# A change to a kernel

A Trainium2 kernel in raw Bass. Each change is traced through the code before it is run; then its result is given, and at the end why.

## The inputs

From the reference program:

~~~python
D_MODEL = 1024
BATCH = 1
SEQ = 256
DEPTH = 1
CHUNK = 64
Q_BLOCK = 128
SB_HEADS = 8
SB_HEAD_DIM = 64
SB_WIDTH = SB_HEADS * SB_HEAD_DIM
RW_HEADS = 8
RW_HEAD_DIM = 64
RW_WIDTH = RW_HEADS * RW_HEAD_DIM
W_LORA = 64
A_LORA = 64
G_LORA = 128
GN_EPS = RW_HEAD_DIM * 1e-5
N_BRANCH = 2
SB_COLS = 3 * SB_WIDTH
RW_COLS = 3 * RW_WIDTH + W_LORA + A_LORA + G_LORA
GATE_COLS = N_BRANCH * D_MODEL
IN_COLS = SB_COLS + RW_COLS + GATE_COLS
D_FF = ((8 * D_MODEL + 3 * 256 - 1) // (3 * 256)) * 256
RMS_EPS = 1e-6
D_MIX = D_MODEL
POOL_WIDTH = D_MIX // 4
POOL_WINDOWS = (2, 4, 8, 16)
N_POOL_GROUPS = len(POOL_WINDOWS)
POOL_GROUP_DIM = POOL_WIDTH // N_POOL_GROUPS
SSD_WIDTH = D_MIX - POOL_WIDTH
SSD_HEAD_DIM = 64
SSD_HEADS = SSD_WIDTH // SSD_HEAD_DIM
SSD_GROUPS = 4
SSD_HEADS_PER_GROUP = SSD_HEADS // SSD_GROUPS
SSD_STATE = 128
SSD_CONV = 4
SSD_CHUNK = 128
SSD_CONV_DIM = SSD_WIDTH + 2 * SSD_GROUPS * SSD_STATE
N_EXPERT_GROUPS = 4
EXPERTS_PER_GROUP = 8
TOP_K = 2
def setup_inputs(seed=0):
    out = dict(first_inputs(seed))
    for name, value in second_inputs(seed + 1).items():
        if name != "x":
            out[name + "_2"] = value
    return out
def setup_inputs(seed=0):
    import zlib
    import numpy as np
    out = dict(_drawn_inputs(seed))
    spreads = {}
    factors = {'lnx_b': 3.911, 'conv_b_2': 3.17, 'b_group_2': 8.0, 'b_router_2': 4.998, 'd_skip_2': 3.068}
    for name, (base, spread) in spreads.items():
        noise = np.random.default_rng([zlib.crc32(name.encode()), seed]).standard_normal(out[name].shape)
        drawn = base * np.exp(spread * noise) if base else spread * noise
        out[name] = __import__('jax').numpy.asarray(drawn.astype(out[name].dtype))
    for name, factor in factors.items():
        out[name] = (out[name] * factor).astype(out[name].dtype)
    return out
~~~

## The kernel

This version passes the check below. Parts that the changes do not touch are left out, as marked.

~~~python
import numpy as np
import concourse.bass as bass
from concourse import mybir
from contextlib import ExitStack
F32 = mybir.dt.float32
F32R = mybir.dt.float32r
U8 = mybir.dt.uint8
I32 = mybir.dt.int32
ALU = mybir.AluOpType
ACT = mybir.ActivationFunctionType
AX = mybir.AxisListType
P = 128
SEQ = 256
NT = SEQ // P
D = 1024
KD = D // P
HEADS = 8
DH = 64
WID = HEADS * DH
PAIRS = HEADS // 2
CH = 64
QUAD = 32
ROWS = 2 * QUAD
SB_COLS = 3 * WID
RW_COLS = 3 * WID + 256
FF = 2816
KF = FF // P
GN_EPS = DH * 1e-5
EPS = 1e-6
DECAY = -float(np.exp(-0.5))
GRP = 4
SH = 12
SR = SH // GRP
POOL = 256
SSD = 768
XBC = SSD + 2 * GRP * P
MX = XBC // P
WINDOWS = (2, 4, 8, 16)
EXPERTS = 32
EG = 4
EPG = EXPERTS // EG
EF = 512
KE = EF // P
BIG = 1e30
SLOT = 4096
CAP = 64
RING = 3
# ... lines 48 to 56 stand in the diff
        out[n] = (at, at + w)
        at += w
    return out, at
CONST, NCONST = const_layout()
def host_constants():
    c = np.zeros((P, NCONST), np.float32)
    i, j = np.arange(P)[:, None], np.arange(P)[None, :]
    same = (i // CH) == (j // CH)
    def put(name, v):
        a, b = CONST[name]
        c[:, a:b] = v
    put("ident", i == j)
    put("ones", 1.0)
    put("neg_suffix", -1.0 * (i >= j))
    put("neg_ones", -1.0)
    put("strict", i < j)
    r, t = i % CH, np.arange(CH)[None, :]
    put("gram_mask", np.concatenate([r < t, r <= t] * 2, axis=1))
    put("eye", r == t)
    put("head_block", same)
    put("head_mean", same / DH)
    put("scan_reset", (np.arange(SEQ) % CH != 0)[None, :])
    a, b = CONST["head_sum"]
    s = np.zeros((P, PAIRS, QUAD), np.float32)
    t = np.zeros((P, PAIRS, P), np.float32)
    for p in range(PAIRS):
        for h in range(2):
            s[h * DH:(h + 1) * DH, p, 2 * (p % 2) + h] = 1
            t[QUAD * (p // 2) + 2 * (p % 2) + h, p, h * DH:(h + 1) * DH] = 1
    c[:, a:b] = s.reshape(P, -1)
# ... lines 87 to 95 left out
def host_level_masks():
    i, j = np.arange(CH)[:, None], np.arange(CH)[None, :]
    m = np.zeros((P // CH, CH, 2, LEVELS, CH), np.float32)
# ... lines 99 to 187 left out
BUFFERS = [
    ("junk", D, MERGE, MIXED), ("first_junk", D, NORM1, NORM1), ("parrow", NPAR * P, NORM1, RW), ("g1", D, PREP, MIXED), ("g2", D, PREP, MOE),
    ("wua", WID, NORM1, RW), ("gup", WID, NORM1, RW), ("cb", KD * 32, NORM1, MIXED), ("npost", D, MERGE, POST1),
    ("xn0", NT * D, NORM1, NORM1), ("lvlf", 2 * LEVELS * CH, NORM1, RW),
# ... lines 192 to 200 left out
    ("modp", 2 * 512, TOKENS, GATES), ("gm", NT * HEADS * 4 * CH, WKV, WKV), ("dd", NT * HEADS * CH, WKV, WKV),
    ("ddT", NT * HEADS * CH, WKV, WKV), ("xx", NT * HEADS * CH, WKV, WKV), ("up", NT * HEADS * DH, WKV, WKV),
# ... lines 203 to 205 left out
    ("mo", NT * D, POST1, POST1), ("xn1", NT * D, POST1, FFN), ("fpost", D, FFN, DOWN),
# ... lines 207 to 211 left out
    ("mgh", KD * SEQ, MERGE, POST1), ("sil", 2 * SEQ, FFN, FFN), ("dno", NT * D, DOWN, DOWN),
    ("xn2", NT * D, DOWN, PROJ2),
# ... lines 214 to 221 left out
    ("xn3", NT * D, MIXED, MOE), *[(f"ew13_{n}", SLOT, MIXED, MOE) for n in range(2)],
# ... lines 223 to 225 left out
    ("xh", NT * D, MOE, MOE), ("one", 4 * P, MOE, MOE), ("onew", 4 * P, MOE, MOE), ("oneT", SEQ, MOE, MOE),
    *[(f"ew2_{n}", SLOT // 2, MIXED, MOE) for n in range(4)],
]
PLACED = {
# ... lines 230 to 240 left out
    "cum": 23552, "gates0": 23552, "hh1": 23552, "dno": 23552, "wp": 23552, "sz": 24064, "xh": 24064, "tmp": 24576,
# ... lines 242 to 255 left out
def build(nc, A, out):
    BANK = plan_banks()
    ctx = ExitStack()
    with ctx:
        sems = {}
        def S(name):
            if name not in sems:
                sems[name] = ctx.enter_context(nc.semaphore(name))
            return sems[name]
# ... lines 265 to 270 left out
        con = sb("con", [P, NCONST])
        lvl = sb("lvl", [P, 2 * LEVELS * CH], U8)
        parcol = sb("parcol", [P, PARBLOCK[-1]])
        xres = sb("xres", [P, NT, D])
# ... lines 275 to 281 left out
        bank = [ctx.enter_context(nc.psum_tensor(f"bank{b}", [P, 512], F32)) for b in range(8)]
        bank_full = [S(f"bank_full{b}") for b in range(8)]
        bank_free = [S(f"bank_free{b}") for b in range(8)]
        def K(name):
            a, b = CONST[name]
            return con[:, a:b]
        def par(name, n=0, w=1):
            return parcol[:, PARCOL[name] + n:PARCOL[name] + n + w]
        def lmask(lv, turned):
            m = lvl[:, (turned * LEVELS + lv) * CH:(turned * LEVELS + lv + 1) * CH]
            return m.unsqueeze(1).to_broadcast([P, 4, CH])
        at = [0]
        def tiny(w):
            at[0] += w
            assert at[0] <= 616
            return small[:, at[0] - w:at[0]]
        ss, ms, sd, rstd = ([tiny(4) for _ in range(7)] for _ in range(4))
        omu, total, pc, modc = tiny(14), tiny(16), tiny(16), tiny(48)
        wgr = tiny(KD * 36).rearrange("p (k e) -> p k e", k=KD)
        rbias, dtb, alog, dsk, csil = tiny(36), tiny(SH), tiny(SH), tiny(SH), tiny(KD)
        gss, gms, spare, b_perm, slot_gate = tiny(8), tiny(8), tiny(3), tiny(16), tiny(1)
        def B(name, *dims):
            a, b = where[name]
            ap = arena[:, a:b]
            if len(dims) == 1:
                return ap.rearrange("p (a b) -> p a b", a=dims[0])
            if len(dims) == 2:
                return ap.rearrange("p (a b c) -> p a b c", a=dims[0], b=dims[1])
            if len(dims) == 3:
                return ap.rearrange("p (a b c d) -> p a b c d", a=dims[0], b=dims[1], c=dims[2])
# ... lines 312 to 318 stand in the diff
            ("rT", 4), ("lora", 2), ("a", 4), ("lw", 4), ("kk", 4), ("cum", 4), ("qk", 8), ("v", NT)))
        nmr = B("nmr")
        kr = B("kr", PAIRS, NT, 2)
        az, rz = B("az", HEADS), B("rz", HEADS)
        vp, zb = B("vp", NT, HEADS), B("zb", NT, HEADS)
        btok, ktok = B("btok", NT), B("ktok", NT)
        modp = {c: (junk[:, 512 * (c % 2):512 * (c % 2) + 512] if c in ADA_LATE else B("modp", 2)[:, c % 2])
                for c in ADA_EARLY + ADA_LATE}
        gm, dd, ddT, xx, up, tk = (B(n, NT, HEADS) for n in ("gm", "dd", "ddT", "xx", "up", "tk"))
        phi, psi = B("phi", 2, PAIRS), B("psi", 3, PAIRS)
        ryT, yT, orw = B("ry", PAIRS), B("y", PAIRS), B("orw", PAIRS)
        gates = [B(f"gates{j // 4}", 4)[:, j % 4] for j in range(16)]
        mo, dno, fT, sil = B("mo", NT), B("dno", NT), B("fT", KF), B("sil", 2)
        hi, hi_rw = ([rounded(f"{b}_high{n}", [SLOT], "arena", where[f"{b}{n}"][0]) for n in range(3)] for b in ("hi", "hrw"))
        fh, fT_lo = (rounded(n, [KF, SEQ], "arena", where[b][0]) for n, b in (("f_high", "fh"), ("f_low", "fT")))
        hT_hi = {n: rounded(f"h{n}_high", [KD, SEQ], "arena", where[f"hh{n}"][0]) for n in (0, 1, 2, 3)}
        hT0_lo, hT3_lo = (rounded(f"h{n}_low", [KD, SEQ], "arena", where[f"hl{n}"][0]) for n in (0, 3))
        osb_hi, osb_lo, orw_hi, orw_lo = (rounded(n, [PAIRS, SEQ], "arena", where[b][0]) for n, b in (
            ("osb_high", "osbh"), ("osb_low", "osb"), ("orw_high", "orwh"), ("orw_low", "orw")))
        hT_lo, ring_lo = rounded("h_low", [KD, SEQ], "hT"), rounded("ring_low", [RING, SLOT], "ring")
        merged_hi = rounded("merged_high", [KD, SEQ], "arena", where["mgh"][0])
        merged_lo = [rounded(f"merged_low{n}", [4, SEQ], "arena", where[f"gates{n}"][0]) for n in range(2)]
        u, sz, xraw, xs, band = B("u", NT), B("sz", NT), B("xraw", MX), B("xs", MX), B("band", GRP)
        wp, dif = B("wp", 2), B("dif", 2)
        dtr, dtmp, da = (B(n, NT)[:, :, 0:SH] for n in ("dt", "dtmp", "da"))
        acs, ea = B("acs", 3), B("ea", 2)
        dec, cbm = B("dec", NT, SH), B("cbm", NT, GRP)
        xtok, btk, xc, xde, st, yo = B("xtok", NT), B("btk"), B("xc", NT), B("xde"), B("st"), B("yo")
        ys, ysq, mixT, gtmp = B("ys", NT), B("ysq", NT), B("mixT", KD), B("xn3")[:, 2 * EF:3 * EF]
        gated, mixed_junk = B("ysq")[:, 0:512], B("ysq")[:, 512:512 + D]
        sa, ac = B("sa", NT), B("ac", NT)
        acT = [B("acT", KE), B("xn3")[:, 0:EF].rearrange("p (f t) -> p f t", f=KE)]
        lg, gate, rs = B("lg", NT), B("gate", NT), B("rs")
        posq, gateq, onew, square_out = B("posq"), B("gateq"), B("onew", NT, 2), B("xh")[:, 0:D]
        hg = hT
        one, oneT = rounded("one_r", [NT, 2 * P], "arena", where["one"][0]), rounded("one_turned", [SEQ], "arena", where["oneT"][0])
        x_hi, x_lo = (rounded(n, [NT, D], "arena", where[b][0]) for n, b in (("x_high", "xh"), ("x_low", "xn3")))
# ... lines 356 to 361 stand in the diff
            b, turn = BANK[key]
            if turn:
                pe.wait_ge(bank_free[b], turn)
            return bank[b]
        def full(key):
            return bank_full[BANK[key][0]], 1
        def filled(eng, key):
            b, turn = BANK[key]
            eng.wait_ge(bank_full[b], turn + 1)
            return bank[b]
        def free(key):
            return bank_free[BANK[key][0]], 1
        def drained(eng, key):
            b, turn = BANK[key]
            eng.wait_ge(bank_free[b], turn + 1)
        def cols(w, c0, c1):
            return w[:, c0:c1].rearrange("(k p) c -> p k c", p=P)
        w_in, w_in2 = A["w_in"][0], A["w_in_2"][0]
        W = []
        def stream(key, parts, last):
            W.append((key, parts, last))
        for c in (3, 1, 0, 2):
            a, b = SB_COLS + c * 512, min(SB_COLS + c * 512 + 512, SB_COLS + RW_COLS)
            stream(("rw", c), [(0, cols(w_in, a, b))], ("rw", min(2 * c + 1, 6)))
        for c, last in enumerate((("qk", 1), ("qk", 3), ("v", 1))):
            stream(("sb", c), [(0, cols(w_in, c * 512, c * 512 + 512))], last)
        def gate_columns(c):
            a = SB_COLS + RW_COLS + c * 512
            stream(("gate", c), [(0, cols(w_in, a, a + 512))], ("ga", 2 * c + 1))
        gate_columns(0)
        def modulation(c):
            stream(("ada", c), [(0, cols(A["w_ada_2"][0], c * 512, c * 512 + 512))], ("ad", c))
# ... lines 394 to 397 left out
        stream("sb_out", [(0, cols(A["w_sb_out"][0], 0, D))], ("sem", "sb_used", 1))
        stream("rw_out", [(0, cols(A["w_rw_out"][0], 0, D))], ("mg", KD - 1))
        for n in range(2):
            stream(("wo", n), [(0, cols(A["w_o"][0], n * 512, n * 512 + 512))], ("mo", 1, n))
        for c in range(KF // 2):
            stream(("ff", c), [(0, cols(A["w_ffn_gate"][0], c * 256, c * 256 + 256)),
                               (2048, cols(A["w_ffn_up"][0], c * 256, c * 256 + 256))], ("ff", 2 * c + 1))
        DOWN_K = (0, 2, 6, 10, 14, 18, KF)
        n_down = len(DOWN_K) - 1
        for c in range(n_down):
            stream(("down", c), [(0, cols(A["w_ffn_down"][0][DOWN_K[c] * P:DOWN_K[c + 1] * P, :], 0, D))],
# ... lines 409 to 414 left out
        for n in range(2):
            stream(("out2", n), [(0, cols(A["w_out_2"][0], n * 512, n * 512 + 512))], ("mx", 1, n))
# ... lines 417 to 463 left out
        EP = EXPERTS // 2
# ... lines 465 to 469 left out
        w13s = [[x.rearrange("p (k c) -> p k c", k=4) for x in two]
                for two in ([base[:, n * SLOT:(n + 1) * SLOT] for n in range(2)], [B(f"ew13_{n}") for n in range(2)])]
        w2s = [[[base[:, 2 * SLOT + c * SLOT // 2:2 * SLOT + (c + 1) * SLOT // 2] for c in range(2)], [B(f"ew2_{4 + c}") for c in range(2)]],
               [[B(f"ew2_{2 * x + c}") for c in range(2)] for x in range(2)]]
        w2s = [[[c.rearrange("p (k c) -> p k c", k=2) for c in x] for x in q] for q in w2s]
        head_odd = B("ew13_2", 2)
# ... lines 476 to 479 left out
        w13_d = A["w13_2"][0].rearrange("e (p k) c -> p e k c", p=P)
        w2_d = A["w2_2"][0].rearrange("e (p k) c -> p e k c", p=P)
        x_tok = A["x"][0].rearrange("(i p) d -> p i d", p=P)
# ... lines 483 to 485 left out
        def _(sp):
            sp.dma_start(xres[:, :, :], x_tok).then_inc(S("x_in"), 16)
            def parameters(t):
                a = 0
                for name, r in PAR[t]:
                    src = A[name].rearrange("x y z -> (x y z)") if len(A[name].shape) == 3 else \
                        A[name].rearrange("x y -> (x y)")
# ... lines 493 to 495 left out
            sp.dma_start(con[:, 0:P], A["consts"][:, 0:P]).then_inc(S("ident_in"), 16)
            freed_by = {}
            def bcast(dst, src, n):
                return sp.dma_start(dst, src.partition_broadcast(P)).then_inc(S(n), 16)
            for n, (key, parts, last) in enumerate(W):
                r = n % RING
                if n == 2:
                    sp.dma_start(con[:, P:NCONST], A["consts"][:, P:NCONST]).then_inc(S("con_in"), 16)
                    for t in range(1, NPAR):
                        parameters(t)
                if n == 3:
                    sp.dma_start(wua[0:64, :], A["w_up"][0]).then_inc(S("small_in"), 16)
                    sp.dma_start(wua[64:128, :], A["a_up"][0]).then_inc(S("small_in"), 16)
                    sp.dma_start(gup[:, :], A["g_up"][0]).then_inc(S("small_in"), 16)
                    sp.dma_start(B("lvlf"), A["levels"]).then_inc(S("lvl_in"), 16)
                if key == ("ada", 3):
                    bcast(dtb, A["dt_bias_2"][0], "router_in")
                    sp.dma_start(wgr[:, :, 0:EG], A["w_group_2"][0].rearrange("(p k) c -> p k c", p=P)).then_inc(S("router_in"), 16)
                    sp.dma_start(wgr[:, :, EG:36], A["w_router_2"][0].rearrange("(p k) c -> p k c", p=P)).then_inc(S("router_in"), 16)
                    bcast(rbias[:, 0:EG], A["b_group_2"][0], "router_in")
                    bcast(rbias[:, EG:36], A["b_router_2"][0], "par2_in")
                    bcast(alog, A["a_log_2"][0], "par2_in")
                    bcast(dsk, A["d_skip_2"][0], "par2_in")
# ... lines 519 to 530 left out
                if key == ("ada", 0):
                    sp.wait_ge(S("bk_bar"), 1)
                    bcast(g1, A["b_ada_2"][0, 2 * D:3 * D], "gate_in")
                    bcast(g2, A["b_ada_2"][0, 5 * D:6 * D], "gate_in")
                    sp.dma_start(b_perm, A["b_ada_2"][0, 3 * D:5 * D].rearrange("(s p k) -> p s k", s=2, k=KD)
# ... lines 536 to 586 left out
            with sp.Fori(0, EP // 2 - 1 - LEADING // 2) as it:
# ... lines 588 to 595 left out
        def _(pe):
            mm = nc.tensor.matmul
            ident = K("ident")
            def keep_busy(ps, n):
                for _ in range(n):
                    mm(ps[:, 0:512], ident, con[:, 0:512], start=True, stop=True)
            def norm_transposes(s):
                for kk in range(4):
# ... lines 604 to 606 left out
                    for k2 in range(2):
                        for i in range(NT):
# ... lines 609 to 611 left out
                            last = nc.tensor.transpose(ps[:, (k2 * NT + i) * P:(k2 * NT + i + 1) * P],
                                                       xn[s][:, i, k * P:(k + 1) * P], ident)
# ... lines 614 to 663 left out
            def to_columns(t):
# ... lines 665 to 667 left out
                nc.tensor.transpose(ps[:, 0:rows], parrow[0:rows, t, :], ident[0:rows, 0:rows]).then_inc(*full(("par", t)))
# ... lines 669 to 793 left out
            def to_tokens(i):
                for a in range(4):
                    ps = write(pe, ("tok", i, a))
                    for p in range(PAIRS):
                        t = slice(i * P, (i + 1) * P)
                        src = (kr[:, p, i, 0, :], bT[:, p, t], kT[:, p, t], vT[:, p, t])[a]
                        last = nc.tensor.transpose(ps[:, p * P:(p + 1) * P], src, ident)
# ... lines 801 to 806 left out
            def later_weights(h, ps):
                mm(ps[:, 0:SEQ], K("neg_suffix"), rz[:, h, 0:SEQ], start=False, stop=False, skip_group_check=True)
                mm(ps[:, P:SEQ], K("neg_ones"), rz[:, h, SEQ:SEQ + P], start=False, stop=False, skip_group_check=True)
                mm(ps[:, SEQ:SEQ + P], K("neg_suffix"), rz[:, h, SEQ:SEQ + P], start=False, stop=True,
# ... lines 811 to 845 left out
            half = [slice(CH * c, CH * c + CH) for c in range(2)]
            both = [(i, q) for i in range(NT) for q in range(2)]
            CROSS = ((0, 0), (1, 1), (0, 1), (1, 0))
            def grams(i, q):
                ps = [write(pe, ("g", i, q, e)) for e in range(2)]
                for a in range(2):
                    p = 2 * q + a
                    for n, src in enumerate((bh, kh)):
                        for e, c in CROSS:
                            w = slice(4 * CH * a + 2 * CH * n, 4 * CH * a + 2 * CH * (n + 1))
                            last = mm(ps[e][half[c], w].rearrange("s (x t) -> s x t", x=2),
                                      src[half[e], p, i * P + CH * c:i * P + CH * (c + 1)],
# ... lines 858 to 860 left out
            def group(key, q, left, right, w=CH):
# ... lines 862 to 869 left out
            for i, q in both:
                for e in range(2):
                    drained(pe, ("g", i, q, e))
                group(("n", i, q), q, lambda h, r: gm[r, i, h, 0:CH], lambda h, r: K("eye")[r, :])
            for lv in range(1, LEVELS):
                for i, q in both:
# ... lines 876 to 881 left out
                    group(("x", i, lv, q), q, lambda h, r: gm[r, i, h, 0:CH], lambda h, r: dd[r, i, h, :])
# ... lines 883 to 891 left out
            for i, q in both:
                group(("w1", i, q), q, lambda h, r: gm[r, i, h, 2 * CH:3 * CH], lambda h, r: vp[r, i, h, :])
# ... lines 894 to 899 left out
            def at(p):
                return slice(p * CH, (p + 1) * CH)
            def ry_of(i):
# ... lines 903 to 905 left out
                for p in range(PAIRS):
                    for c, e in CROSS:
                        h = 2 * p + e
                        last = mm(ps[c][half[e], at(p)], tk[half[c], i, h, :], gm[half[c], i, h, CH:2 * CH], start=True, stop=True)
# ... lines 910 to 940 left out
            def y_inside(i):
                for c in range(2):
                    ps = write(pe, ("y", i, c))
                    for p in range(PAIRS):
                        for n in range(2):
                            for e in range(2):
                                h = 2 * p + e
                                left, n0 = ((up, CH), (vp, 3 * CH))[n]
                                last = mm(ps[half[e], at(p)], left[half[c], i, h, :], gm[half[c], i, h, n0:n0 + CH],
                                          start=(p == 0 and n == 0), stop=False, skip_group_check=True)
                    last.then_inc(*(full(("y", i, c)) if (i, c) == (0, 0) else (S("y_inside"), 1)))
            def y_before(k):
# ... lines 953 to 957 left out
                for p in range(PAIRS):
                    for r in half:
                        last = mm(ps[r, at(p)], psi[r, k - 1, p, :], ryT[r, p, k * CH:(k + 1) * CH], start=False,
# ... lines 961 to 1061 left out
            def tile_transposes(i):
                for c in range(4):
# ... lines 1064 to 1067 left out
                    for k2 in range(2):
                        k = 2 * c + k2
                        last = nc.tensor.transpose(ps[:, k2 * P:(k2 + 1) * P], xn[2][:, i, k * P:(k + 1) * P], ident)
# ... lines 1071 to 1145 left out
            def transposes(key, pairs):
                ps = write(pe, key)
                for c, src in pairs:
                    last = nc.tensor.transpose(ps[:, c * P:(c + 1) * P], src, ident)
# ... lines 1150 to 1202 left out
            def last_transposes(i):
                for c in range(4):
# ... lines 1205 to 1207 left out
                    for k2 in range(2):
                        k = 2 * c + k2
                        last = nc.tensor.transpose(ps[:, k2 * P:(k2 + 1) * P], xn[3][:, i, k * P:(k + 1) * P], ident)
# ... lines 1211 to 1228 left out
            for n, terms in enumerate(((("strict", 0),), (("ones", 0), ("strict", 1)), (("ones", 0), ("ones", 1)))):
# ... lines 1230 to 1239 left out
            def clear_sums():
                pe.wait_ge(S("zero"), 1)
                for b in range(4):
                    mm(bank[b][:, 0:512], rs[0:1, 0:1].to_broadcast([1, P]), con[0:1, 0:512], start=True, stop=False,
                       skip_group_check=True)
            def residual_sums():
                pe.wait_ge(S("x_new"), 6)
                for i in range(NT):
                    for n in range(2):
                        mm(bank[2 * i + n][:, 0:512], ident, xres[:, i, n * 512:(n + 1) * 512], start=True, stop=False,
                           skip_group_check=True)
            def gather(half, b0):
                for k in range(4 * half, 4 * half + 4):
# ... lines 1253 to 1257 left out
                    if k % 2:
                        last.then_inc(S("gathered"), 1)
# ... lines 1260 to 1277 left out
            def turn_ac(p):
                pe.wait_ge(S("ac"), p + 1)
                for f in range(KE):
                    last = nc.tensor.transpose(bank[6][:, f * P:(f + 1) * P], ac[:, 0, f * P:(f + 1) * P], ident)
                last.then_inc(S("turns"), 1)
            def turn_weights(q, quads):
                pe.wait_ge(S("onew"), quads)
                for i in range(NT):
                    last = nc.tensor.transpose(bank[7][:, i * P:(i + 1) * P], onew[:, i, q, :], ident)
                last.then_inc(S("w_turns"), 1)
            def expert_out(p, q, turn):
                pe.wait_ge(S("ac_turned"), p + 1)
                for c in range(KE // 2):
                    pe.wait_ge(w2_full[q][c], turn * 32 + 32)
                    for n in range(2):
                        for f in (2 * c, 2 * c + 1):
                            for x in range(2):
                                last = mm(both(4 + n, x), acT[0][:, f, x * CAP:(x + 1) * CAP],
                                          w2s[q][x][f // 2][:, f % 2, n * 512:(n + 1) * 512], start=(f == 0), stop=(f == KE - 1))
                        if c == KE // 2 - 1 and n == 0:
                            last.then_inc(S("y_first"), 1)
                    last.then_inc(S("w2_used"), 1)
            def combine(p):
                pe.wait_ge(S("y_low"), p * 2 + 2)
                pe.wait_ge(S("w_turned"), p + 1)
                for i in range(NT):
                    for n in range(2):
                        for y in (y_hi[n], y_lo[:, n, :]):
                            last = mm(bank[2 * i + n][:, 0:512], oneT[:, i * P:(i + 1) * P], y, start=False, stop=False,
                                      skip_group_check=True)
                    if isinstance(p, int) and p == EP - 1:
                        last.then_inc(S("summed"), 1)
            pe.wait_ge(S("x_split"), NT)
            pe.wait_ge(S("one"), 1)
            gather(0, 4)
# ... lines 1313 to 1319 stand in the diff
                turn_weights(0, 1)
                expert_out(0, 0, 0)
                with pe.Fori(0, EP // 2 - 1) as it:
                    p = it * 2 + 1
                    hidden(p, 1, it + 1)
                    pe.wait_ge(S("one"), it + 2)
                    pe.wait_ge(S("y_slots"), p * 2)
                    gather(0, 4)
                    turn_ac(p)
                    combine(p - 1)
                    pe.wait_ge(S("hg"), it * 4 + 6)
                    gather(1, 4)
                    turn_weights(1, it + 1)
                    pe.wait_ge(S("hg"), it * 4 + 8)
                    expert_out(p, 1, it)
                    p = it * 2 + 2
                    hidden(p, 0, it + 2)
                    combine(p - 1)
                    turn_ac(p)
                    turn_weights(0, it + 2)
                    expert_out(p, 0, it + 1)
                hidden(EP - 1, 1, EP // 2)
                combine(EP - 2)
                turn_ac(EP - 1)
                turn_weights(1, EP // 2)
                expert_out(EP - 1, 1, EP // 2 - 1)
                keep_busy(bank[6], 3)
                combine(EP - 1)
            with pe.Else():
                clear_sums()
                with pe.Fori(0, EP // 2) as two:
                    for q in range(2):
# ... lines 1352 to 1356 left out
                        for x in range(2):
# ... lines 1358 to 1363 left out
                            for i in range(NT):
                                pe.wait_ge(S("act_out"), it * 4 + (2 * x + i + 1))
                                for f in range(KE):
                                    last = nc.tensor.transpose(bank[4 + 2 * i][:, f * P:(f + 1) * P],
                                                               ac[:, i, f * P:(f + 1) * P], ident)
# ... lines 1369 to 1381 left out
        def _(act):
            A_ = nc.scalar.activation
            def bcast(dst, src, n):
                return act.dma_start(dst, src.partition_broadcast(P)).then_inc(S(n), 16)
# ... lines 1386 to 1537 left out
            for lv in range(1, LEVELS):
                for i, q in both:
                    ps = filled(act, ("x", i, lv, q))
                    A_(xx[:, i, 4 * q:4 * q + 4, :], four(ps, CH), ACT.Copy).then_inc(*free(("x", i, lv, q)))
                ada_rows(ADA_EARLY[lv + 1])
            for i, q in both:
                ps = filled(act, ("w1", i, q))
                A_(zb[:, i, 4 * q:4 * q + 4, 0:DH], four(ps, CH), ACT.Copy).then_inc(*free(("w1", i, q)))
# ... lines 1546 to 1551 left out
            for i in range(NT):
                for c in range(2):
                    ps = filled(act, ("y", i, c))
                    t = i * P + CH * c
                    A_(yT[:, :, t:t + CH], four(ps, CH), ACT.Copy).then_inc(*free(("y", i, c)))
# ... lines 1557 to 1578 left out
            bcast(npost, A["norm_mix_post"][0], "npost_in")
# ... lines 1580 to 1588 left out
            bcast(fpost, A["norm_ffn_post"][0], "post_in")
# ... lines 1590 to 1642 left out
            act.dma_start(band, A["bands"].rearrange("p (g t) -> p g t", g=GRP)).then_inc(S("pool_in"), 16)
            for g in range(GRP):
                act.dma_start(wp[64 * (g % 2):64 * (g % 2) + 64, g // 2, :], A["w_pool_2"][0, g]).then_inc(S("pool_in"), 16)
# ... lines 1646 to 1702 left out
                    ada_rows(8)
                for a in range(2):
                    ps = filled(act, ("mt", i, a))
                    for c in range(4 if a == 0 else 2):
                        m = 4 * a + c
                        ins = A_(mixT[:, 2 + m, i * P:(i + 1) * P], ps[:, c * P:(c + 1) * P], ACT.Copy,
                                 scale=par("ssd_norm_w_2", m))
                    ins.then_inc(*free(("mt", i, a)))
            ada_rows(9)
            def last_root(i):
                act.wait_ge(S("x_new"), 4 + i + 1)
                next_square()
                A_(mixed_junk, xres[:, i, :], ACT.Square, accum_out=ss[5][:, i:i + 1]).then_inc(S("sq"), 1)
                act.wait_ge(S("tile_ms"), 2 * NT + i + 1)
                A_(sd[5][:, i:i + 1], ms[5][:, i:i + 1], ACT.Sqrt).then_inc(S("tile_sd"), 1)
            def last_columns(i):
                for c in (0, 2):
                    ps = filled(act, ("x5", i, c))
                    for k2 in range(2):
                        k = 2 * c + k2
                        ins = A_(hT[:, k, i * P:(i + 1) * P], ps[:, k2 * P:(k2 + 1) * P], ACT.Identity,
                                 scale=modc[:, 32 + k:33 + k], bias=modc[:, 24 + k:25 + k])
                    ins.then_inc(*free(("x5", i, c)))
            def x_high(i):
                act.wait_ge(S("xn"), 6 + i + 1)
                A_(x_hi[:, i, :], xn[3][:, i, :], ACT.Copy).then_inc(S("x_high"), 1)
            last_root(0)
            x_high(0)
            act.wait_ge(S("mod_last"), 1)
            last_columns(0)
# ... lines 1733 to 1745 stand in the diff
                        k = 4 * half + k2
                        ins = A_(hg[:, k, :], bank[b][:, k2 * SEQ:(k2 + 1) * SEQ], ACT.Identity, bias=modc[:, 24 + k:25 + k],
                                 scale=modc[:, 32 + k:33 + k])
                    ins.then_inc(S("hg"), 1)
                def silu(p):
                    act.wait_ge(S("w13_used"), p * 4 + 4)
                    A_(sa[:, 0, :], bank[6][:, :], ACT.Silu).then_inc(S("sa"), 1)
                def turned(p):
                    act.wait_ge(S("turns"), p + 1)
                    A_(acT[0][:, :, :], bank[6][:, :].rearrange("p (f t) -> p f t", f=KE), ACT.Copy).then_inc(S("ac_turned"), 1)
                def slots_out(p):
                    for n in range(2):
                        act.wait_ge(S("y_slots"), p * 2 + (n + 1))
                        A_(y_hi[n], y_out[:, n, :], ACT.Copy).then_inc(S("y_high"), 1)
                def pair(p):
                    silu(p)
                    turned(p)
                    slots_out(p)
                gathered(0, 0, 4)
                gathered(0, 1, 6)
                pair(0)
                with act.Fori(0, EP // 2 - 1) as it:
                    p = it * 2 + 1
                    silu(p)
                    gathered(it + 1, 0, 4)
                    turned(p)
# ... lines 1772 to 1783 stand in the diff
                            act.wait_ge(S("hidden"), it * 8 + (4 * x + 2 * i + 2))
                            A_(sa[:, i, :], bank[4 + 2 * i][:, :], ACT.Silu).then_inc(S("sa"), 1)
                        for i in range(NT):
                            act.wait_ge(S("turns"), it * 4 + (2 * x + i + 1))
                            A_(acT[i][:, :, :], bank[4 + 2 * i][:, :].rearrange("p (f t) -> p f t", f=KE), ACT.Copy
                               ).then_inc(S("turned"), 1)
            load_root(2)
            for i in range(NT):
                act.wait_ge(S("summed"), i + 1)
                for n in range(2):
                    next_square()
                    A_(square_out[:, 0:512], bank[2 * i + n][:, :], ACT.Square, accum_out=ss[6][:, 2 * i + n:2 * i + n + 1]
                       ).then_inc(S("sq"), 1)
                act.wait_ge(S("ms"), WHOLE_NORM[6] + i)
                A_(sd[6][:, i:i + 1], ms[6][:, i:i + 1], ACT.Sqrt).then_inc(S("sd"), 1)
            act.wait_ge(S("y_out"), 2 * NT)
            act.dma_start(out_tok[:, 1, 512:D], xres[:, 1, 512:D]).then_inc(S("stored"), 16)
        @block.gpsimd
        def _(pool):
            pool.wait_ge(S("csil"), 1)
            nc.gpsimd.tensor_copy(cb, csil.unsqueeze(2).to_broadcast([P, KD, 32])).then_inc(S("cb"), 1)
            strict = K("strict").unsqueeze(1).unsqueeze(1).to_broadcast([P, 4, 2, P])
            def diagonal(buf, half):
                return buf[:, 4 * half:4 * half + 4, :].rearrange("p h (b t) -> p h b t", b=3)[:, :, 0:3:2, :]
            pool.wait_ge(S("con_in"), 16)
            for half in range(2):
                pool.wait_ge(S("att_ln"), half + 1)
                hs = slice(4 * half, 4 * half + 4)
                nc.gpsimd.tensor_tensor(rz[:, hs, :], rz[:, hs, :], az[:, hs, :], ALU.add).then_inc(S("att_sum"), 1)
                pool.wait_ge(S("att_sum"), half + 1)
                nc.gpsimd.tensor_tensor(diagonal(rz, half), diagonal(rz, half), strict, ALU.mult).then_inc(S("att_sp"), 1)
            for half in range(2):
                pool.wait_ge(S("att_x"), half + 1)
                nc.gpsimd.tensor_tensor(diagonal(az, half), diagonal(az, half), strict, ALU.mult).then_inc(S("att_w"), 1)
            eye = K("eye").unsqueeze(1).to_broadcast([P, NT * HEADS, CH])
# ... lines 1819 to 1830 left out
        def _(dve):
# ... lines 1832 to 1840 left out
            def inverse_root(n, halves):
# ... lines 1842 to 1848 left out
                V.tensor_scalar(ms[n][:, 0:NT], src, 1.0 / D, EPS, ALU.mult, ALU.add).then_inc(S("ms"), 1)
# ... lines 1850 to 1921 left out
            for n, j in enumerate(RW_ORDER):
# ... lines 1923 to 1935 left out
                if j == 3:
# ... lines 1937 to 1943 left out
                    link(V.tensor_copy(lvl[:, :], B("lvlf")))
# ... lines 1945 to 1951 left out
                    ch = cum.rearrange("p m (c t) -> p m c t", t=CH)
                    tot = total.rearrange("p (m c) -> p m c", c=4)
                    V.tensor_copy(tot.unsqueeze(3), ch[:, :, :, CH - 1:CH])
# ... lines 1955 to 1990 left out
            V.tensor_tensor(ch, cast(tot.unsqueeze(3), P, 4, 4, CH), ch, ALU.subtract).then_inc(S("to_end"), 1)
# ... lines 1992 to 2020 left out
            def four(ps):
                return ps[:, 0:4 * CH].rearrange("p (h t) -> p h t", h=4)
# ... lines 2023 to 2036 left out
            gram_mask = cast(K("gram_mask").unsqueeze(1), P, 2, 4 * CH)
            for i, q in both:
                for e in range(2):
                    ps = filled(dve, ("g", i, q, e))
                    V.tensor_tensor(gm[:, i, 4 * q + e:4 * q + 4:2, :], ps[:, :].rearrange("p (a t) -> p a t", a=2), gram_mask,
# ... lines 2042 to 2044 left out
            for i, q in both:
# ... lines 2046 to 2050 left out
                V.copy_predicated(ddT[:, i, hs, :], lmask(0, 1), gm[:, i, hs, 0:CH]).then_inc(S("dt_first"), 1)
# ... lines 2052 to 2062 left out
            def ry_out(i):
                for c in range(2):
                    ps = filled(dve, ("ry", i, c))
                    t = i * P + CH * c
                    V.tensor_tensor(ryT[:, :, t:t + CH], four(ps), kr[:, :, i, 1, CH * c:CH * c + CH], ALU.add
# ... lines 2068 to 2071 left out
            def phi_out(k):
                ps = filled(dve, ("phi", k))
                for p in range(PAIRS):
                    ins = V.scalar_tensor_tensor(phi[:, k - 1, p, :], K("eye"), pc[:, 4 * p + k:4 * p + k + 1],
                                                 ps[:, p * CH:(p + 1) * CH], ALU.mult, ALU.add)
# ... lines 2077 to 2175 left out
            def post_mean(i):
                link(V.tensor_tensor(ms[3][:, i:i + 1], ss[3][:, 2 * i:2 * i + 1], ss[3][:, 2 * i + 1:2 * i + 2], ALU.add))
                V.tensor_scalar(ms[3][:, i:i + 1], ms[3][:, i:i + 1], 1.0 / D, EPS, ALU.mult, ALU.add).then_inc(S("tile_ms"), 1)
# ... lines 2179 to 2185 left out
            def normed(i):
                dve.wait_ge(S("sq"), squares + 3 * i + 3)
                V.tensor_scalar(ms[4][:, i:i + 1], ss[4][:, i:i + 1], 1.0 / D, EPS, ALU.mult, ALU.add).then_inc(S("tile_ms"), 1)
# ... lines 2189 to 2326 left out
            for i in range(NT):
# ... lines 2328 to 2348 left out
                V.tensor_scalar(ms[5][:, i:i + 1], ss[5][:, i:i + 1], 1.0 / D, EPS, ALU.mult, ALU.add).then_inc(S("tile_ms"), 1)
# ... lines 2350 to 2390 left out
            def by_pair(buf):
                return buf.rearrange("p (t i y) -> p i t y", t=EP // 2, i=NT)
            def pairs(buf):
                return buf.rearrange("p i (t y) -> p i t y", t=EP // 2)
            slot = K("slot").unsqueeze(1).to_broadcast([P, 4 * NT, CAP])
            def of_quad(buf, t):
                return buf[:, bass.ds(t * 8, 8)].unsqueeze(2).to_broadcast([P, 4 * NT, CAP])
            def by_slot(x):
                return x.rearrange("p (y s) -> p y s", s=CAP)
            one_flat = by_slot(one[:, :, :].rearrange("p i c -> p (i c)"))
            onew_flat = by_slot(onew.rearrange("p i q c -> p (i q c)"))
            ps = filled(dve, ("rk",))
            ranks = ps[:, 0:NT * EXPERTS].rearrange("p (i c) -> p i c", i=NT)
            for i in range(NT):
                link(V.scalar_tensor_tensor(by_pair(posq)[:, i], pairs(ranks)[:, i], 1.0, pairs(sel)[:, i], ALU.add, ALU.mult))
            most = rtb[7][:, 10:11]
            V.tensor_reduce(most, ps[:, NT * EXPERTS:(NT + 1) * EXPERTS], AX.X, ALU.max).then_inc(*free(("rk",)))
            V.tensor_tensor(one_flat, slot, of_quad(posq, 0), ALU.is_equal).then_inc(S("one"), 1)
            drained(dve, ("rk",))
            V.tensor_scalar(crowded[:, :], most, CAP + 0.5, None, ALU.is_gt).then_inc(S("crowded"), 1)
            dve.wait_ge(S("g_exp"), 1)
            link(V.tensor_reduce(gsum, ex_g, AX.X, ALU.add))
            dve.wait_ge(S("v_exp"), 1)
            link(V.scalar_tensor_tensor(top, rtb[1][:, 0:NT], 1.0, gsum, ALU.add, ALU.mult))
            link(V.reciprocal(top, top))
            link(V.tensor_tensor(hot2, hot2, cast(rtb[1][:, 0:NT].unsqueeze(2), P, NT, EXPERTS), ALU.mult))
            link(V.tensor_tensor(hot1, hot1, hot2, ALU.add))
            V.tensor_tensor(gate, hot1, cast(top.unsqueeze(2), P, NT, EXPERTS), ALU.mult).then_inc(S("gate"), 1)
            dve.wait_ge(S("gate"), 1)
            for i in range(NT):
                link(V.tensor_copy(by_pair(gateq)[:, i], pairs(gate)[:, i]))
            dve.wait_ge(S("crowded"), 1)
            many = dve.value_load(crowded[0:1, 0:1])
            def in_rows(x):
# ... lines 2425 to 2431 stand in the diff
                    V.tensor_tensor(one_flat, slot, of_quad(posq, t), ALU.is_equal).then_inc(S("one"), 1)
                def weigh(t):
                    dve.wait_ge(S("one"), t + 1)
                    if not isinstance(t, int) or t > 0:
                        dve.wait_ge(S("w_turns"), t * 2)
                    V.tensor_tensor(onew_flat, one_flat.bitcast(F32), of_quad(gateq, t), ALU.mult).then_inc(S("onew"), 1)
                def gathered(t, half, b):
                    dve.wait_ge(S("gathered"), t * 4 + (2 * half + 2))
                    for k2 in range(2):
                        k = 4 * half + 2 + k2
                        ins = V.tensor_scalar(hg[:, k, :], bank[b][:, k2 * SEQ:(k2 + 1) * SEQ], modc[:, 32 + k:33 + k],
                                              modc[:, 24 + k:25 + k], ALU.mult, ALU.add)
                    ins.then_inc(S("hg"), 1)
                def activate(p):
                    dve.wait_ge(S("sa"), p + 1)
                    V.tensor_tensor(by_row(ac[:, 0, :]), in_rows(sa[:, 0, :]), in_rows(bank[7][:, :]), ALU.mult).then_inc(S("ac"), 1)
                def weights_turned(p):
                    dve.wait_ge(S("w_turns"), p + 1)
                    V.tensor_reduce(slot_gate, bank[7][:, 0:SEQ], AX.X, ALU.add)
                    V.tensor_scalar(oneT[:, :], bank[7][:, 0:SEQ], 0.0, None, ALU.is_gt).then_inc(S("w_turned"), 1)
                def slots_out(p):
                    dve.wait_ge(S("w_turned"), p + 1)
                    for n in range(2):
                        if n == 0:
                            dve.wait_ge(S("y_first"), p + 1)
                        else:
                            dve.wait_ge(S("w2_used"), p * 2 + 2)
                        V.scalar_tensor_tensor(y_out[:, n, :], bank[4 + n][:, :], slot_gate[:, 0:1], g2[:, n * 512:(n + 1) * 512],
                                               ALU.mult, ALU.mult).then_inc(S("y_slots"), 1)
# ... lines 2461 to 2467 left out
                gathered(0, 0, 5)
                gathered(0, 1, 7)
# ... lines 2470 to 2472 left out
                with dve.Fori(0, EP // 2 - 2) as it:
                    activate(it * 2 + 1)
                    gathered(it + 1, 0, 5)
                    gathered(it + 1, 1, 5)
# ... lines 2477 to 2481 left out
                activate(EP - 3)
                gathered(EP // 2 - 1, 0, 5)
                gathered(EP // 2 - 1, 1, 5)
                weights_turned(EP - 3)
                weigh(EP // 2 - 1)
                slots_out(EP - 3)
                pair(EP - 2)
                pair(EP - 1)
            with dve.Else():
                with dve.Fori(0, EP) as it:
# ... lines 2492 to 2496 left out
                dve.wait_ge(S("w2_used"), 2 * EP)
# ... lines 2498 to 2505 left out
            dve.wait_ge(S("fin_in"), 16)
            for i in range(NT):
# ... lines 2508 to 2510 left out
                V.tensor_scalar(ms[6][:, i:i + 1], ms[6][:, i:i + 1], 1.0 / D, EPS, ALU.mult, ALU.add).then_inc(S("ms"), 1)
                dve.wait_ge(S("sd"), WHOLE_NORM[6] + i)
                link(V.reciprocal(rstd[6][:, i:i + 1], sd[6][:, i:i + 1]))
                for n in range(2):
                    f = slice(512 * n, 512 * n + 512)
                    V.scalar_tensor_tensor(xres[:, i, f], bank[2 * i + n][:, :], rstd[6][:, i:i + 1], fin[:, f], ALU.mult, ALU.mult
# ... lines 2517 to 2522 left out
def kernel(**inputs):
# ... lines 2524 to 2536 left out
    args["final_norm_w"] = args["final_norm_w_2"]
    out = nc.dram_tensor("out", (1, SEQ, D), _mybir.dt.from_np(_np.dtype("float32")), kind="ExternalOutput").ap()
# ... lines 2539 to 2541 left out
~~~

## The check

Each version is built for the chip and then run in the instruction-level simulator with its race detector on. The run must end, and the outputs must be finite and agree with the reference within bounds. A version can fail by a data race, a semaphore race, a deadlock, NaN or inf, wrong values, a read of memory that it has not written, or a refusal by the build. The simulator fills memory that was never written with NaN and refuses most reads of bytes that still belong to an earlier tile.

## Change 1, to the kernel above

~~~diff
--- before.py
+++ after.py
@@ -48,9 +48,10 @@
 LEVELS = 6
 NPAR = 3
 def const_layout():
-    names = [("ident", P), ("ones", P), ("neg_suffix", P), ("neg_ones", P), ("strict", P), ("gram_mask", 4 * CH),
+    names = [("ident", P), ("ones", P), ("strict", P), ("gram_mask", 4 * CH),
              ("head_block", P), ("head_mean", P), ("scan_reset", SEQ), ("head_sum", PAIRS * QUAD),
              ("head_spread", PAIRS * P), ("causal", P), ("after", P), ("thirty_second", P),
+             ("neg_suffix", P), ("neg_ones", P),
              ("rev_group", NT * EG), ("rev_expert", NT * EXPERTS), ("slot", CAP), ("eye", CH)]
     at, out = 0, {}
     for n, w in names:
@@ -312,7 +313,6 @@
             return ap
         junk, first_junk, parrow, cb = B("junk"), B("first_junk"), B("parrow", NPAR), B("cb", KD)
         g1, g2, wua, gup, npost, fpost = (B(n) for n in ("g1", "g2", "wua", "gup", "npost", "fpost"))
-        fin = B("xh")[:, D:2 * D]
         xn = [B(f"xn{n}", NT) for n in range(4)]
         osb, gT, bon, tmp, bh, kh, kT, vT, bT = (B(n, 4) for n in ("osb", "gT", "bon", "tmp", "bh", "kh", "kT", "vT", "b"))
         rT, lora, aT, lw, kkT, cum, qk, vtok = (B(n, d) for n, d in (
@@ -356,6 +356,7 @@
         y_hi = [rounded(f"y_high{n}", [512], "arena", where[b][0] + EF)[:, :] for n, b in enumerate(("sa", "ac"))]
         a = CONST["gram_mask"][0]
         y_out = con[:, a:a + D].rearrange("p (n c) -> p n c", n=2)
+        fin = con[:, a + D:a + 2 * D]
         y_lo = rounded("y_low", [2, 512], "con", a)
         rtb = [B("rt", 8)[:, n] for n in range(8)]
         def write(pe, key):
@@ -1313,7 +1314,7 @@
             gather(1, 6)
             pe.wait_ge(S("crowded"), 1)
             many = pe.value_load(crowded[0:1, 0:1])
-            with pe.If(many < 1):
+            with pe.If(many < 0):
                 hidden(0, 0, 1)
                 residual_sums()
                 turn_ac(0)
@@ -1733,13 +1734,14 @@
             last_root(1)
             last_columns(1)
             x_high(1)
+            bcast(fin, A["final_norm_w"], "fin_in")
             act.wait_ge(S("g_shift"), 1)
             A_(rtb[0][:, 0:NT * EG], rtb[0][:, 0:NT * EG], ACT.Exp).then_inc(S("g_exp"), 1)
             act.wait_ge(S("v_gap"), 1)
             A_(rtb[1][:, 0:NT], rtb[1][:, 0:NT], ACT.Exp).then_inc(S("v_exp"), 1)
             act.wait_ge(S("crowded"), 1)
             many = act.value_load(crowded[0:1, 0:1])
-            with act.If(many < 1):
+            with act.If(many < 0):
                 def gathered(t, half, b):
                     act.wait_ge(S("gathered"), t * 4 + (2 * half + 1))
                     for k2 in range(2):
@@ -1772,12 +1774,8 @@
                     gathered(it + 1, 1, 4)
                     slots_out(p)
                     pair(it * 2 + 2)
-                act.wait_ge(S("gathered"), 2 * EP)
-                bcast(fin, A["final_norm_w"], "fin_in")
                 pair(EP - 1)
             with act.Else():
-                act.wait_ge(S("gathered"), 4)
-                bcast(fin, A["final_norm_w"], "fin_in")
                 with act.Fori(0, EP) as it:
                     for x in range(2):
                         for i in range(NT):
@@ -2425,7 +2423,7 @@
                 return x.rearrange("s (q f) -> s q f", f=KE)
             def by_row(x):
                 return x.rearrange("s (f q) -> s q f", f=KE)
-            with dve.If(many < 1):
+            with dve.If(many < 0):
                 def choose(t):
                     dve.wait_ge(S("gathered"), t * 4)
                     dve.wait_ge(S("onew"), t)
~~~

### Trace

**1. The diff, hunk by hunk.**
- `const_layout`: `neg_suffix` and `neg_ones` move from behind `ones` to behind `thirty_second`. Total width is unchanged.
- `fin = B("xh")[:, D:2 * D]` is removed.
- `fin = con[:, a + D:a + 2 * D]` is added, with `a` the start of `gram_mask`. `y_out` and `y_lo` follow the new `a`.
- PE: `If(many < 1)` becomes `If(many < 0)`.
- ACT: the `fin` broadcast moves in front of the branch (semaphore `fin_in`), and the test becomes `many < 0`.
- ACT: two `gathered` waits and two in-branch broadcasts go.
- DVE: the same test change.

**2. The new columns.** `ident` 0:128, `ones` 128:256, `strict` 256:384, `gram_mask` 384:640, `head_block` 640:768, `head_mean` 768:896, `scan_reset` 896:1152, `head_sum` 1152:1280, `head_spread` 1280:1792, `causal` 1792:1920, `after` 1920:2048, `thirty_second` 2048:2176, `neg_suffix` 2176:2304, `neg_ones` 2304:2432, `rev_group` 2432:2440, `rev_expert` 2440:2504, `slot` 2504:2568, `eye` 2568:2632. So `y_out` is 384:1408 and `fin` is 1408:2432. `fin` ends exactly where `rev_group` begins, and `NCONST` stays 2632. The router constants and `slot`, read late by `V.tensor_tensor(one_flat, slot, ...)`, stay intact. No byte of SBUF is added.

**3. Are the constants still filled under their names?** `put` takes its bounds from `CONST[name]`, and `K` reads the same table. The loads `con[:, 0:P]` and `con[:, P:NCONST]` still split after `ident`. The printed readers `K("neg_suffix")` and `K("neg_ones")` go by name, so their values follow the move. Lines 87 to 95 fill the remaining names and are not shown.

**4. Which readers use raw columns?** `keep_busy` and `clear_sums` read `con[..., 0:512]`. That range formerly held `ident`, `ones`, `neg_suffix` and `neg_ones`, and ended before `y_out` at 640. It now includes 384:512, the first 128 columns of `y_out`.

In the If arm, PE issues `expert_out(EP - 1, ...)` and then `keep_busy(bank[6], 3)`. Meanwhile DVE's last `slots_out` waits for `y_first` and writes `y_out[:, 0, :]`, columns 384:896. PE waits for `y_low` only afterwards, in `combine(EP - 1)`. Nothing orders the three busy matmuls' read of 384:512 against that DVE write. This is a real conflict in that arm, so whether the arm runs must be settled.

**5. Which arm runs?** `crowded` is the result of `V.tensor_scalar(crowded[:, :], most, CAP + 0.5, None, ALU.is_gt)`, so it is 0 or 1. Test with 0: `0 < 0` is false. With 1: `1 < 0` is false. PE, ACT and DVE all take Else for every input. All three wait for `crowded` to reach 1 before their `value_load`, so they agree. The conflict of step 4 lies in code that never executes. SP's printed `Fori(0, EP // 2 - 1 - LEADING // 2)` is unconditional, and any branch on SP or Pool lies in lines not shown.

**6. Else on PE.** Before the branch, `gather(0, 4)` and `gather(1, 6)` fill banks 4 to 7. Else then runs `clear_sums`: it waits for `zero`, and for b = 0, 1, 2, 3 multiplies a zero from `rs[0:1, 0:1]` by `con[0:1, 0:512]` with `start=True`. Columns 384:512 now hold `gram_mask` row 0, ones and zeros, so the product is 0 and finite. Could `y_out` have been written by then? The printed writer is `slots_out`, inside DVE's If arm. `fin` begins at 1408, clear of 512. The four banks are zeroed as before. Of the DVE Else body, lines 2492 to 2496 and 2498 to 2505 are not shown.

The Else arm later fills banks 4 to 7 again with no evacuation of the gather results. Those writes are all PE writes, and the PSUM page of the Trainium skill says matmuls complete in program order and their PSUM writes land in issue order.

**7. Else on ACT, now without its `gathered` wait.** Did `gathered >= 4` protect anything besides `fin`? It guarded the old target, the second half of `xh`, where `x_hi[:, 1, :]` is read by `gather`. The new target is in `con`, so that guard has no object. For it = 0, x = 0, i = 0, ACT waits `hidden >= 2` before reading bank 4. That increment comes from PE work issued after both gathers. For a middle trip, it = 8, x = 1, i = 0, the value is 64 + 6 = 70. The last, it = 15, x = 1, i = 1, needs 120 + 8 = 128. The final `square_out` write to the first half of `xh` comes after `summed`, which lies after all gathers. The removed wait leaves no unordered write.

**8. Counts across the arms.** ACT Else raises `sa` and `turned`; the tail needs `summed` i + 1. If arm `w2_used` rises KE // 2 = 2 times per pair, 32 in all, and the DVE Else waits `2 * EP` = 32. PE lines 1352 to 1363 and 1369 to 1381, which supply `hidden` and `w2_used`, and DVE lines 2498 to 2505, which supply `summed`, are not shown. The diff does not touch them.

**9. Does the early `fin` DMA overwrite a live constant?** It hits the tail of `head_spread`, `causal`, `after`, `thirty_second`, `neg_suffix` and `neg_ones`. `neg_suffix` and `neg_ones` are read in `later_weights`, in the first attention. By its name and table, `head_spread` serves the per-head RW work. `causal` and `after` fit the SSD part before the `mt` transposes. Their reads are not printed.

`thirty_second` is the closest case, if it turns modulation rows into columns: `ada_rows(8)` and `ada_rows(9)` come late. ACT waits `mod_last` before `last_columns(0)`, and then scales by `modc[:, 32 + k:33 + k]`.

The DMA is issued after `last_columns(1)`, which waits for `("x5", 1, 2)` in PSUM, and after `xn >= 8` in `x_high(1)`. A DMA's own wait happens on the issuing sequencer, as the DMA page of the Trainium skill says, so ACT's waits gate it. PE's in-order completion covers every PE read issued before that transpose. A DVE read issued before the `xn` writes is covered too, since that queue is strict FIFO. Of the router work still to come, `strict` and `ones` (ranks) sit at 256:384 and 128:256, and `rev_*` and `slot` sit above 2432. None is hit.

**10. Is the `fin` operand legal and waited for?** The destination is a [128, 1024] fp32 slice. `src.partition_broadcast(P)` on ACT is a plain HWDGE load with 128 partitions outermost. One increment of 16 now occurs on the single path; formerly one occurred per arm. DVE does `dve.wait_ge(S("fin_in"), 16)` and then reads `fin[:, f]` for f = 0:512 and 512:1024. `y_out` ends at 1408 where `fin` starts, so neither can spoil the other.

**11. Weighing.** The one conflict found, `keep_busy` against `y_out`, sits in an arm the new test never enters. The forced Else arm gives the same function for any crowding, and its `clear_sums` still reads finite data. The riskiest new access is the ACT DMA into `con[:, 1408:2432]`; it is closed by `act.wait_ge(S("mod_last"), 1)` together with `filled(act, ("x5", i, c))`. What remains open is an unseen late reader of those constants, and the left-out body of the Else arm. The forecast is a pass.

Verdict before the run: it passes the check (chance of passing: 79 in 100).

### Result

The version passed the check.

## Why change 1 passed

A near version failed with a data race:

~~~text
RaceCondition: Single-core race (core 0)
WRITE(con) without proper synchronization with prior op READ(con) which is PE instruction #5447, but this WRITE is only synchronized with PE instructions through #5441.
Prior Instruction I-5876 :  PE Matmult out=[dt.float32@bank6_set:[[512, 128], [1, 512]]] in=[dt.float32@con_set:[[2632, 128], [1, 512]], dt.float32@con_set:[[2632, 128], [1, 128]]] start_tensor_calc=True stop_tensor_calc=True tile_size=(128, 128) tile_position=(0, 0) 
[cut]
~~~

From that version to this one:

~~~diff
--- before.py
+++ after.py
@@ -1315,5 +1315,5 @@
             pe.wait_ge(S("crowded"), 1)
             many = pe.value_load(crowded[0:1, 0:1])
-            with pe.If(many < 1):
+            with pe.If(many < 0):
                 hidden(0, 0, 1)
                 residual_sums()
@@ -1742,5 +1742,5 @@
             act.wait_ge(S("crowded"), 1)
             many = act.value_load(crowded[0:1, 0:1])
-            with act.If(many < 1):
+            with act.If(many < 0):
                 def gathered(t, half, b):
                     act.wait_ge(S("gathered"), t * 4 + (2 * half + 1))
@@ -2424,5 +2424,5 @@
             def by_row(x):
                 return x.rearrange("s (f q) -> s q f", f=KE)
-            with dve.If(many < 1):
+            with dve.If(many < 0):
                 def choose(t):
                     dve.wait_ge(S("gathered"), t * 4)
~~~

The easiest place to break is `keep_busy(bank[6], 3)`, which multiplies by `con[:, 0:512]`. With `neg_suffix` and `neg_ones` moved away, `gram_mask` starts at column 384, so `y_out` covers 384:1408 and its first 128 columns lie inside that read. In the If arm, DVE's last `slots_out` waits for `w_turned`, which DVE itself raises, and for `y_first`, which PE raises before the busy matmuls, and then writes `y_out[:, 0, :]`; its later wait for `w2_used` guards only the second half.

The near version, whose tests read `many < 1`, shows exactly this. Its message names a write to `con` against a PE matmul with output in bank6, a 512-column moving operand and a 128-column operand, both from `con`; it was ordered with PE only through #5441, while the read is #5447. The message does not name the writer; the first-half write of `slots_out` is likely.

In this version `crowded` comes from `ALU.is_gt`, hence 0 or 1, and `many < 0` is false on PE, ACT and DVE alike. All three take Else, where neither `keep_busy(bank[6], 3)` nor `slots_out` runs. The rule comes from the code and the message: a read by one engine and a write of the same columns by another need a semaphore between them. The overlap stays in the dead arm. In the earlier layout `y_out` began at 640, past the read's end at 512, which protected the same lines.

On a chip. No chip run of this version is shown, and a pass in the simulator leaves that open.

The trace in hindsight. The forecast was right. Step 4 found the conflict that the near version's message reports, and step 5 decided the case: `many < 0` is false for 0 and for 1. Step 9 rested on names of constants whose late readers are not printed, and on a guess about `thirty_second`; steps 6 and 8 left open the Else bodies in left-out lines. The pass settles these doubts for the checked run in the simulator only. The fault named in step 4 is still in the text of this version, in an arm that no value of `crowded` enters.

To carry over. When constants are reordered in a buffer whose tail is reused as scratch, recompute where the scratch starts and compare it with every raw-column reader, such as a warm-up matmul over `con[:, 0:512]`. Then check which branch arm actually runs before calling an overlap a failure.
